# A change to a kernel

A Trainium2 kernel in raw Bass. Each change is traced through the code before it is run; then its result is given, and at the end why.

## The inputs

From the reference program:

~~~python
D_MODEL = 2048
BATCH = 1
SEQ = 256
DEPTH = 1
CHUNK = 64
Q_BLOCK = 128
SSM_WIDTH = 1024
SSM_GROUP = 16
SSM_GROUPS = SSM_WIDTH // SSM_GROUP
SSM_STATE = 64
ATTN_WIDTH = 1024
N_HEADS = 8
HEAD_DIM = ATTN_WIDTH // N_HEADS // 2
V_DIM = 2 * HEAD_DIM
IN_WIDTH = SSM_WIDTH + 3 * ATTN_WIDTH + 2 * D_MODEL
_FF_RAW = -(-8 * D_MODEL // 3)
D_FF = -(-_FF_RAW // 256) * 256
N_BUCKETS = 32
MAX_DISTANCE = 128
RMS_EPS = 1e-6
SUBLN_EPS = 1e-5
DEPTH_2 = 2
CONV_DIM = 512
CONV_K = 3
MLA_HEADS = 8
QK_NOPE = 128
QK_ROPE = 64
QK_HEAD = QK_NOPE + QK_ROPE
V_DIM_2 = 128
MLA_DIM = MLA_HEADS * V_DIM_2
Q_LORA = 512
KV_LORA = 256
ROPE_THETA = 10000.0
RWKV_HEADS = 8
RWKV_N = 64
RWKV_DIM = RWKV_HEADS * RWKV_N
DECAY_LORA = 64
A_LORA = 64
RWKV_SHIFT_SIZES = (RWKV_DIM, DECAY_LORA, RWKV_DIM, RWKV_DIM, A_LORA)
RWKV_SHIFT_DIM = 3 * RWKV_DIM + DECAY_LORA + A_LORA
RWKV_GN_EPS = 64e-5
MIX_DIM = CONV_DIM + MLA_DIM + RWKV_DIM
IN_TOTAL = sum(IN_SIZES)
LN_EPS = 1e-5
def setup_inputs(seed=0):
    out = dict(first_inputs(seed))
    for name, value in second_inputs(seed + 1).items():
        if name != "x":
            out[name + "_2"] = value
    return out
def setup_inputs(seed=0):
    import zlib
    import numpy as np
    out = dict(_drawn_inputs(seed))
    spreads = {}
    factors = {'norm1_w': 2.839,
     'lam_re': 64.0,
     'lam_im': 33.704,
     'log_step': 23.081,
     'ssm_b_re': 45.528,
     'ssm_b_im': 45.331,
     'ssm_c_re': 47.096,
     'ssm_c_im': 47.136,
     'b_glu': 8.0,
     'q_norm_w': 5.386,
     'k_norm_w': 5.582,
     'lambda_k1': 2.677,
     'lambda_k2': 4.225,
     'subln_w': 5.797,
     'norm2_w': 3.679,
     'q_norm_g_2': 8.0,
     'kv_norm_g_2': 8.0,
     'rwkv_w0_2': 3.111,
     'rwkv_w2_2': 5.172,
     'rwkv_k_k_2': 64.0,
     'rwkv_k_a_2': 5.894,
     'rwkv_gn_g_2': 46.576,
     'rwkv_gn_b_2': 48.081}
    for name, (base, spread) in spreads.items():
        noise = np.random.default_rng([zlib.crc32(name.encode()), seed]).standard_normal(out[name].shape)
        drawn = base * np.exp(spread * noise) if base else spread * noise
        out[name] = __import__('jax').numpy.asarray(drawn.astype(out[name].dtype))
    for name, factor in factors.items():
        out[name] = (out[name] * factor).astype(out[name].dtype)
    return out
~~~

## The kernel

This version passes the check below. Parts that the changes do not touch are left out, as marked.

~~~python
from contextlib import ExitStack
import numpy as np
import concourse.bass as bass
from concourse import mybir
F32 = mybir.dt.float32
F32R = mybir.dt.float32r
I32 = mybir.dt.int32
ALU = mybir.AluOpType
ACT = mybir.ActivationFunctionType
AXX = mybir.AxisListType.X
MUL, ADD, SUB, MAX = ALU.mult, ALU.add, ALU.subtract, ALU.max
T = 256
# ... lines 13 to 25 left out
MATS = ["ident", "flip", "bd", "ones", "si", "eye", "lv01", "lv23", "lv45", "zero", "causal", "rot"]
COLS = ["eps6", "eps5", "epsg", "halfpi", "sgn", "nsgn", "par0", "par1", "half0", "half1", "freq", "magic"]
# ... lines 28 to 30 left out
def constants():
    s, t = np.meshgrid(np.arange(128), np.arange(128), indexing="ij")
    row, low = s % 64, t % 64
    m = {
        "ident": s == t, "flip": s + t == 127, "bd": s // 64 == t // 64, "ones": s >= 0,
# ... lines 36 to 44 left out
    c = {
        "eps6": 1e-6 + 0.0 * p, "magic": MAGIC + 0.0 * p, "eps5": 1e-5 + 0.0 * p, "epsg": 64e-5 + 0.0 * p, "halfpi": np.pi / 2 + 0.0 * p,
# ... lines 47 to 56 left out
        self.at = {n: i + 1 for i, n in enumerate(names)}
    def __call__(self, name, turn=0):
        return self.sem, self.per * turn + self.at[name]
    def made(self, name, turn=0):
        self.made_so_far += 1
        assert self.made_so_far == self.per * turn + self.at[name], (name, turn)
        return self.sem
class Job:
    def __init__(self, name, W, pieces, KT, home, tokens=False, first=0, half=None):
        self.name, self.W, self.pieces, self.KT = name, W, pieces, KT
        self.home, self.tokens, self.first, self.half = home, tokens, first, half
        self.kind, self.layer = name.removeprefix("h_")[:-1], name[-1]
        self.deep = 2 if half is None else 4
class Pace:
    def __init__(self, ends):
        self.ends, self.t, self.due, self.cap = ends, 0, 0.0, 0
    def go(self, n):
        a, self.t = self.t, max(self.t, min(self.t + n, self.cap))
        return range(a, self.t)
    def share(self, w):
        self.due += w
        n = int(self.due + 1e-6)
        self.due -= n
# ... lines 80 to 85 stand in the diff
MLA_HEADS = ((0, 1, 4, 5), (3, 2, 7, 6))
DIFF_TURNS = (("S", 0), ("T", 0), ("OS", 0), ("T", 1), ("O", 1), ("N", 0),
              ("S", 2), ("T", 2), ("OS", 2), ("T", 3), ("O", 3), ("N", 1))
MLA_SHARE = {"S": 1.6, "T": 1, "O": 1}
MLA_TURNS = tuple((x, u) for u in range(4) for x in "STO")
RWKV_SHARES = [2, 2, 5, 1, 1.5, 1, 1.5, 1.5, 0.75] + [0.75, 0.25] * 4 + [0.75, 1.25] + [1, 1.5, 0.75, 0.75, 0.75, 1, 1.5, 1, 3]
def rwkv_turns():
# ... lines 93 to 105 left out
def program(nc, A, out, ctx):
    def sem(name):
        return ctx.enter_context(nc.semaphore(name))
    def marks(name, *names):
        return Marks(sem(name), *names)
# ... lines 111 to 114 left out
    B = [banks[:, 512 * i:512 * i + 512] for i in range(8)]
# ... lines 116 to 120 left out
    at = [0]
# ... lines 122 to 163 left out
    M = {k: cst[:, 128 * i:128 * i + 128] for i, k in enumerate(MATS[:4])}
    M.update({k: cst[:, NFIRST + 128 * i:NFIRST + 128 * i + 128] for i, k in enumerate(MATS[4:])})
    iota, reset = cst[:, 512:512 + T], cst[:, 512 + T:512 + 3 * T]
    K = {k: cst[:, 512 + 3 * T + i:512 + 3 * T + i + 1] for i, k in enumerate(COLS)}
    ident, eye, halves = M["ident"], M["eye"][:, 0:64], cst[:, 512 + 3 * T + COLS.index("half0"):512 + 3 * T + COLS.index("half0") + 2]
    two_blocks = NFIRST + 128 * (MATS.index("zero") - 4)
    MASK = cst[:, two_blocks:two_blocks + 256]
    LV = [M[f"lv{n // 2 * 2}{n // 2 * 2 + 1}"][:, 64 * (n % 2):64 * (n % 2) + 64] for n in range(6)]
# ... lines 172 to 180 left out
    sqr = [alloc(f"sqr{i}", 512) for i in range(2)]
    rsd = alloc("rsd", 256)
    lamc = alloc("lamc", 8)
    dg, ss, bns, mv, rs = rsd, alloc("ss", 8), alloc("bns", 48), alloc("mv", 8), alloc("rs", 8)
    PHASE = like_the_parts()
    at[0] = (ARENA - 384) // 8 * 8
# ... lines 187 to 189 left out
    def param(key, pieces):
# ... lines 191 to 197 left out
        PC[key] = nrow
        nrow += n
    def col(key, i=0):
        return pcol[:, PC[key] + i:PC[key] + i + 1]
# ... lines 202 to 214 left out
    for k, n, vec in (("w0", 4, A["rwkv_w0_2"]), ("a0", 4, A["rwkv_a0_2"]), ("kk", 4, A["rwkv_k_k_2"]),
                      ("ka", 4, A["rwkv_k_a_2"]), ("gng", 4, A["rwkv_gn_g_2"]), ("gnb", 4, A["rwkv_gn_b_2"]),
                      ("rk", 4, A["rwkv_r_k_2"].rearrange("l a b -> l (a b)")),
                      ("conv", 12, A["conv_w_2"].rearrange("l a b -> l (a b)")), ("qg", 4, A["q_norm_g_2"]),
                      ("kvg", 2, A["kv_norm_g_2"]), ("lng", 16, A["ln_g_2"]), ("lnb", 16, A["ln_b_2"])):
# ... lines 220 to 222 left out
    at[0] = PHASE
# ... lines 224 to 241 left out
    at[0] = UNITS
# ... lines 243 to 245 left out
    at[0] = SCR
# ... lines 247 to 251 left out
    DE = [(alloc(f"dE0{i}", 384), alloc(f"dE1{i}", 384), alloc(f"dpT{i}", 384), alloc(f"dst{i}", 16)) for i in range(2)]
    at[0] = QK
    YP = Pair("YP", 2048)
    at[0] = AFTER
# ... lines 256 to 259 left out
    at[0] = PHASE
    FF = Pair("FF", 44 * T)
    gt = [alloc(f"gt{i}", 512) for i in range(4)]
    at[0] = (ARENA - 1024) // 8 * 8
    ang, nn, cosT, sinT = alloc("ang", T), alloc("nn", T), alloc("cosT", T), alloc("sinT", T)
    at[0] = (ARENA - 1024) // 8 * 8
    csq = alloc("csq", 2 * T)
    at[0] = PHASE
# ... lines 268 to 272 left out
    ckv, cq = v3(alloc("ckv", 512), 2), v3(alloc("cq", 1024), 4)
# ... lines 274 to 293 left out
    at[0] = LAYER
    MXr, MXc = Pair("MXr", 1024), Pair("MXc", 1024)
    at[0] = LOCAL
# ... lines 297 to 300 left out
    ME = [(alloc(f"mP{i}", 384), alloc(f"mpT{i}", 384), alloc(f"mst{i}", 8)) for i in range(2)]
    OWN = like_the_parts()
    CQ, CK = Pair("CQ", 1024), Pair("CK", 512)
    at[0] = OWN
    MXa = Pair("MXa", 2048)
    at[0] = LOCAL
# ... lines 307 to 309 left out
    at[0] = OWN + 4096
    first_rows.append(alloc("first_rows1", 1024))
    assert at[0] <= ARENA - 1024
    at[0] = XX_AT
    g4, ends, crow = alloc("g4", 2048), alloc("ends", 8), place("crow", 512, F32R)[:, :]
# ... lines 315 to 340 left out
    for l in range(2):
        W, Wq, Wk = A["w_in_2"][l], A["w_uq_2"][l], A["w_ukv_2"][l]
        add(f"misc{l}", W, [(4416, 64), (5504, 64), (2816, 64), (2816, 64), (2560, 256)], 16, "VA")
        for name, c, home in (("rk", 4480, "V"), ("rv", 4992, "V"), ("rr", 3904, "V"), ("cq", 2048, "V"),
                              ("rg", 5568, "VA"), ("cc", 512, "V"), ("ch", 1024, "V"), ("cg", 1536, "VA"),
# ... lines 346 to 356 left out
        for c in range(4):
            add(f"xo{c}{l}", A["w_out_2"][l], [(512 * c, 512)], 16, "VV", first=12, tokens=True)
    STEP, PIECE, ENDS, OF, NA, NV, na, nv, filled = [], [], {}, {}, {}, {}, 0, 0, [0] * RAW
    wide_jobs, summed_jobs = 0, 0
    for i, j in enumerate(jobs):
        j.banks = (0, 1) if i % 2 == 0 else (2, 3)
        for m in range(0, j.KT, j.deep):
            k, p = (j.first + m) % j.KT, len(PIECE)
# ... lines 365 to 405 left out
    RSA, RSV = marks("rstd_a", "s"), marks("rstd_v", "r")
    NST, NHI, NLV = marks("n_st", "s"), marks("n_hi", "h"), marks("n_lo", "l")
# ... lines 408 to 424 left out
    HCA, HSV = marks("half_copy", "c"), marks("half_sum", "r")
    HALF, HLF = ("xo30", "xo31"), marks("half", "h")
    YSA, YSV, ASA, ASV = marks("y_hi", "h"), marks("y_lo", "l"), marks("a_hi", "h"), marks("a_lo", "l")
    GV, GA, YSL = marks("glu_v", "g"), marks("glu_hi", "h"), marks("glu_lo", "l")
    GSP, MTN, MSA, MSV = marks("m_p", "a"), marks("m_turn", "t"), marks("m_hi", "h"), marks("m_lo", "l")
    FTN, FSA, FSV = marks("f_turn", "t"), marks("f_hi", "h"), marks("f_lo", "l")
    ROV, ROA = marks("ang_v", "c", "f", "n1", "n2", "c1", "c2", "c3", "s", "m"), marks("ang_a", "sin", "abs", "cos")
# ... lines 432 to 438 stand in the diff
    MOE, MXA, MXV = marks("mo_v", "o"), marks("mo_hi", "h"), marks("mo_lo", "l")
    RT = [marks(f"rw_t{c}", "l1", "l2", "kk", "kr", "rk", "vt", "pb0", "pb1", "ta", "tb", "pk0", "pk1", "tk", "L0", "q",
                "p1", "xx1", "xt1", "p2", "xx2", "xt2", "p3", "xx3", "xt3", "p4", "xx4", "xt4", "p5", "xt5",
                "au0", "au1", "rf0", "rf1", "s0", "s1", "s2", "y0", "y1", "mean", "var", "vr") for c in range(2)]
    RV = [marks(f"rw_v{c}", "cum", "sg", "t1", "mx", "rt", "kp0", "kp", "kk", "kb", "rr", "bti", "bh", "rk", "bon",
                "pb0", "pb1", "la", "pk0", "pk1", "x0", "q", "xs", "xt1", "xt2", "xt3", "xt4", "xt5",
                "au1", "rp0", "ft0", "rp1", "ft1", "s0", "s1", "s2", "yc", "rv", "g1", "g2", "out") for c in range(2)]
# ... lines 446 to 448 left out
    NORM = {"cq0": (0, 2, 0), "ck0": (2, 1, 1), "cq1": (3, 2, 2), "ck1": (5, 1, 3)}
    def normed(key, m):
        return NLV("l", NORM[key][0] + m)
# ... lines 452 to 463 left out
    def _(e):
# ... lines 465 to 468 left out
        def weights(p):
            j, k, _, _ = PIECE[p]
# ... lines 471 to 473 left out
            dst, o = raw[r].rearrange("p (t c) -> p t c", t=j.deep), 0
            for c, w in j.pieces:
                src = j.W[128 * k:128 * k + 128 * j.deep, c:c + w].rearrange("(t p) c -> p t c", p=128)
                e.dma_start(dst[:, :, o:o + w], src).then_inc(s_raw[r], 16)
# ... lines 478 to 516 left out
    def _(e):
        at, taken = Pace(ENDS), {}
# ... lines 519 to 522 left out
        def mm(o, lhsT, rhs, start, stop):
            return e.matmul(o, lhsT, rhs, start=start, stop=stop, skip_group_check=True)
        def operand(j, k):
# ... lines 526 to 542 left out
            elif n == "pq" and k % 2 == 0:
                e.wait_ge(*normed(f"cq{l}", k // 2))
            elif n == "kn0" and k % 2 == 0:
                e.wait_ge(*normed(f"ck{l}", k // 2))
# ... lines 547 to 553 left out
        def moving(j, k):
# ... lines 555 to 563 left out
            if n[:2] in ("nq", "pq"):
                return CQ.tile(k)
            if n[:2] in ("kn", "vn"):
                return CK.tile(k)
# ... lines 568 to 570 left out
        def step(t):
            j, k, p, i, first = STEP[t]
            end, w = t + 1 == ENDS[j.name], wp[p % PARTS]
            if first:
# ... lines 575 to 591 left out
            elif j.half is not None:
                for kk in range(2):
                    xh, both_parts = XX.hi(256 * (k + kk), 256 * (k + kk) + 256), XX.tiles(k + kk)
                    for m in range(2):
                        b, c = B[j.banks[m]], (512 * i + 256 * kk + 128 * m, 512 * i + 256 * kk + 128 * m + 128)
                        if first and kk == 0:
# ... lines 598 to 602 left out
            elif j.tokens:
                for h in range(2):
                    (xh, xl), b, c = [x[:, 128 * h:128 * h + 128] for x in moving(j, k)], B[j.banks[h]], (512 * i, 512 * i + 512)
                    mm(b, xh, w.hi(*c), first, False)
                    mm(b, xh, w.lo(*c), False, False)
                    last = mm(b, xl, w.hi(*c), False, end)
            else:
                xh, xl = moving(j, k)
                for m in range(4):
                    d, c = B[j.banks[m // 2]][:, 256 * (m % 2):256 * (m % 2) + 256], (512 * i + 128 * m, 512 * i + 128 * m + 128)
                    mm(d, w.hi(*c), xh, first and m % 2 == 0, False)
                    mm(d, w.hi(*c), xl, False, False)
                    last = mm(d, w.lo(*c), xh, False, end)
            if i == 1:
                last.then_inc(s_mm, 1)
# ... lines 618 to 626 stand in the diff
            if stage == 0:
                e.wait_ge(s_x[g // 2], 32)
            elif stage < 3:
                e.wait_ge(*freed(f"{('wo', 'fd')[stage - 1]}{g // 2}", 1))
            else:
                e.wait_ge(*LX("x", 2 * (g // 2) + 1))
            for k in range(2):
# ... lines 634 to 657 left out
        def entered(stage):
            for g in range(10):
                if g < 8:
                    turned_x(stage, g)
                if stage == 0 and g == 9:
                    bank(6, *XR("r"))
                    e.wait_ge(*XD("d"))
                    mm(B[6][:, 0:256], M["ones"], dg, True, True).then_inc(XRP.made("p"), 1)
                if g > 1:
                    main(at.go(2))
# ... lines 668 to 683 left out
        for _ in range(5):
# ... lines 685 to 722 left out
        main(at.go(4))
# ... lines 724 to 749 left out
        def attended(b, V, h, pT, o, first, s):
            mm(B[b][:, o:o + 256], V[:, 0, 128 * h:128 * h + 128], pT[:, 0:256], first, False)
            mm(B[b][:, o + 128:o + 256], V[:, 1, 128 * h:128 * h + 128], pT[:, 256:384], False, True).then_inc(s, 1)
        for what, u in DIFF_TURNS:
            for c in range(2):
# ... lines 755 to 768 left out
                else:
# ... lines 770 to 772 left out
                    mm(B[4 + c], M["ones"], nrm[c][0], True, True).then_inc(ONP.made("n", p), 1)
                main(at.share(2.9))
        main(at.go(10))
        main(at.until("ga3"))
        at.limit("wo3")
        for c in range(4):
            main(at.until(f"ps{c}"))
            main(at.go(6))
            turned_m(c)
        for c in range(4):
# ... lines 783 to 785 left out
            main(at.go(6))
            turned_x(1, 2 * c)
            turned_x(1, 2 * c + 1)
        for c in range(11):
            main(at.until(f"fu{c}"))
            main(at.go(6))
            turned_f(c)
        for c in range(4):
# ... lines 794 to 796 left out
            main(at.go(6))
            turned_x(2, 2 * c)
            turned_x(2, 2 * c + 1)
        def r_stage(l, c, i):
# ... lines 801 to 803 left out
            PB, PK = X["PB"].rearrange("p (q n k s) -> p q n k s", q=2, n=4, k=3), q4(X["PK"])
# ... lines 805 to 835 left out
            def crossed(src, k0, k1):
                bank(a, *V_(k0, l))
                bank(b, *V_(k1, l))
                for n in range(4):
                    for h in range(2):
                        for q in range(2):
# ... lines 842 to 844 left out
                            if n == 3 and h == 1:
                                last.then_inc(P_.made((k0, k1)[q], l), 1)
            if i == 0:
# ... lines 848 to 852 left out
                for j in range(2):
                    for key, z, h in (("l1", a, half[0]), ("l2", b, half[1])):
                        w = 128 * (2 * c + j)
                        last = mm(B[z][:, 256 * j:256 * j + 256], w2a2[h, w:w + 128], wa[h, :], j == 0, j == 1)
                        if j:
                            last.then_inc(P_.made(key, l), 1)
# ... lines 859 to 866 left out
            elif i == 3:
                bank(a, *V_("bon", l))
                e.wait_ge(*V_("rk", l))
                mm(B[a], M["bd"], X["t0"], True, True).then_inc(P_.made("rk", l), 1)
# ... lines 871 to 986 left out
            elif i == 25:
                bank(a, *V_("yc", l))
                e.wait_ge(*A_("y1", l))
                mm(B[a], M["bd"], X["yo"], True, True).then_inc(P_.made("mean", l), 1)
# ... lines 991 to 997 left out
                by_channel(a, X["rv"]).then_inc(P_.made("vr", l), 1)
                main(at.until(f"rg{l}"))
        e.wait_ge(s_cst, 16)
        for l in range(2):
            at.limit(f"mg0{l}")
            main(at.until(f"rr{l}"))
            for c, i, w in rwkv_turns():
# ... lines 1005 to 1016 stand in the diff
            main(at.until(f"nq0{l}"))
            emptied(e, f"pq{l}")
            for i in range(3):
                n = 2 if i < 2 else 1
                x = pair(qp, i) if i < 2 else kpe
                bank(4 + i, *RV_("a", 3 * l + i))
                mm(B[4 + i][:, 0:256 * n], M["rot"], x, True, True).then_inc(RPE.made("r", 3 * l + i), 1)
# ... lines 1024 to 1026 left out
            for what, u in MLA_TURNS:
                for c in range(2):
                    h, k = MLA_HEADS[c][u], 8 * l + 2 * u + c
                    P, pT, _ = ME[c]
                    if what == "S" and c == 0:
                        two = [(B[4 + i], MLA_HEADS[i][u], slice(64 * (MLA_HEADS[i][u] % 2), 64 * (MLA_HEADS[i][u] % 2) + 64)) for i in range(2)]
                        e.wait_ge(*RV_("d", 3 * l + 2))
                        for i, (b, g, _) in enumerate(two):
# ... lines 1035 to 1075 left out
    def _(e):
        at = Pace(ENDS)
        tt, ts, stt = e.tensor_tensor, e.tensor_scalar, e.scalar_tensor_tensor
        def least(d, x, y, scale, m):
            return e.tensor_tensor_reduce(d, x, y, scale, 3.0e38, ADD, ALU.min, m)
# ... lines 1081 to 1086 left out
        def evac_half(j):
# ... lines 1088 to 1090 left out
            if n in ("cq", "cc", "cg", "rg", "mg0", "mg1"):
                x = {"cq": cq, "cc": cu, "cg": cu, "rg": rg}[n] if n[:2] != "mg" else mg
# ... lines 1093 to 1095 left out
            S = pair(cy, h) if n == "ch" else sqr[j.summed % 2]
            tt(v2(S), v2(S), rest, ADD).then_inc(s_evV, 1)
            if n in ("rk", "rv", "rr"):
                z = ("rk", "rv", "rr").index(n)
                dst, key, o = ((kx, "muk", 4), (vx, "muv", 8), (rx, "mu", 0))[z]
                turn = 3 * l + z
                e.wait_ge(s_evV, j.freed[0][1])
                for q in range(2):
                    m = 2 * h + q
                    ts(dst[:, m, :], S[:, 256 * q:256 * q + 256], omu[:, 16 * l + o + m:16 * l + o + m + 1],
                       None, MUL).then_inc(SH.made("abcd"[m], turn), 1)
                for q in range(2):
                    m = 2 * h + q
                    e.wait_ge(*SH("abcd"[m], turn))
                    last = stt(out=dst[:, m, 1:256], in0=S[:, 256 * q:256 * q + 255], scalar=col(f"{key}{l}", m),
                               in1=dst[:, m, 1:256], op0=MUL, op1=ADD)
# ... lines 1112 to 1132 left out
        def evac(j):
# ... lines 1134 to 1139 left out
            if n == "u":
                e.wait_ge(*XR("r"))
                for i in range(2):
                    tt(uT[:, 4 * int(l) + 2 * i:4 * int(l) + 2 * i + 2, :], v3(b[i], 2), wide3(rsd, 2, 256), MUL).then_inc(s_evV, 1)
# ... lines 1144 to 1206 left out
                        e.wait_ge(s_lg[c], 16)
                        tt(x, x, lng[:, 512 * c:512 * c + 512], MUL).then_inc(LXG.made("g", 2 * c + i), 1)
        def main(steps):
            for t in steps:
                j, _, p, i, _ = STEP[t]
                if i:
                    if p + 3 < NP and not (t + 1 == ENDS[j.name] and j.name == "xo30"):
# ... lines 1214 to 1224 stand in the diff
            for i in range(n + 1):
                if i < n:
                    if i > 1:
# ... lines 1228 to 1234 stand in the diff
                    e.wait_ge(*NHI("h", first + m))
                    lo(dst.lo(512 * m, 512 * m + 512), sqr[m % 2], dst.hi_f(512 * m, 512 * m + 512)).then_inc(NLV.made("l", first + m), 1)
                if i > 1:
                    main(at.go(2))
        at.limit("gs2")
        def roots(stage):
            e.wait_ge(*XQ("q", 8 * stage + 7))
            e.tensor_reduce(rs[:, 0:2], v3(ss, 2), AXX, ADD).then_inc(XS.made("s", stage), 1)
            e.wait_ge(*XA("s", stage))
            e.reciprocal(rs[:, 2:4], rs[:, 2:4]).then_inc(XD.made("r", stage), 1)
# ... lines 1245 to 1249 left out
        def rest_of_x(stage, g):
# ... lines 1251 to 1257 left out
            else:
                last = lo(XX.lo(w.start, w.stop), v2(b if stage == 2 else sqr[g % 2]), XX.hi_f(w.start, w.stop))
# ... lines 1260 to 1264 left out
        for g in range(10):
# ... lines 1266 to 1273 left out
            if g > 1:
                main(at.go(2))
# ... lines 1276 to 1322 left out
        e.reciprocal(den, den).then_inc(SV.made("rd"), 1)
# ... lines 1324 to 1359 left out
        for d, x in zip(BP, (m3, m4)):
            for q in range(2):
                last = ts(b3(d)[:, :, 16 * q:16 * q + 16], b3(x), K[f"half{q}"], None, MUL)
# ... lines 1363 to 1377 left out
        for t in range(16):
            u, (zi_, p_) = sets[t % 2], turns[t % 4]
            frames = lambda key: v3(u[key], 2).unsqueeze(2).broadcast_to([128, 2, 2, 256])
# ... lines 1381 to 1401 left out
            elif t == 13:
                e.wait_ge(*DQ("s"))
                e.reciprocal(qkn, qkn).then_inc(DR.made("c"), 1)
# ... lines 1405 to 1419 left out
        main(at.go(4))
# ... lines 1421 to 1433 left out
        def d_scores(c, u):
            h, k = HEADS[c][u], 2 * u + c
            E0, E1, _, st = DE[c]
# ... lines 1437 to 1445 left out
            for m in range(2):
                sm = st[:, 4 * m + 2:4 * m + 4]
                e.wait_ge(*EXP(f"e{m}", k))
                e.reciprocal(sm, sm).then_inc(DS.made(f"rc{m}", k), 1)
# ... lines 1450 to 1461 left out
        for what, u in DIFF_TURNS:
            for c in range(2):
# ... lines 1464 to 1467 left out
                elif what == "N":
# ... lines 1469 to 1471 left out
                    e.reciprocal(sd, sd).then_inc(ONV.made("r", p), 1)
# ... lines 1473 to 1479 left out
        main(at.go(10))
# ... lines 1481 to 1486 left out
        for c in range(4):
            main(at.until(f"ps{c}"))
            main(at.go(6))
# ... lines 1490 to 1492 left out
        for c in range(4):
# ... lines 1494 to 1496 left out
            main(at.go(6))
# ... lines 1498 to 1501 left out
        def gated(c):
            main(at.until(f"fu{c}"))
            main(at.go(6))
# ... lines 1505 to 1510 left out
        main(at.go(4))
# ... lines 1512 to 1514 left out
        ts(ang, ang, K["freq"], None, MUL).then_inc(ROV.made("f"), 1)
# ... lines 1516 to 1528 left out
        for c in range(4):
# ... lines 1530 to 1532 left out
            main(at.go(6))
            rest_of_x(2, 2 * c)
            rest_of_x(2, 2 * c + 1)
        def r_stage(l, c, i):
# ... lines 1537 to 1539 left out
            PB, PK = X["PB"].rearrange("p (q n k s) -> p q n k s", q=2, n=4, k=3), q4(X["PK"])
            rc, kc, vc = pair(rx, c), pair(kx, c), pair(vx, c)
            def own(x, key, j):
                return x[:, 256 * j:256 * j + 256], col(f"{key}{l}", 2 * c + j)
            if i == 1:
# ... lines 1545 to 1552 left out
                e.reciprocal(X["rn"], X["rn"]).then_inc(V_.made("rt", l), 1)
# ... lines 1554 to 1579 left out
            elif i in (4, 6):
                k, D = ("pb", PB[:, :, :, 0:2, :]) if i == 4 else ("pk", PK)
                for q, z in ((0, a), (1, b)):
                    d = D[:, q].rearrange("p n k s -> p n (k s)") if i == 4 else D[:, q]
                    e.wait_ge(*P_(f"{k}{q}", l))
                    tt(d, n4(z), wide3(M["si"], 4, 128), MUL).then_inc(V_.made(f"{k}{q}", l), 1)
# ... lines 1586 to 1624 left out
            elif i == 26:
                e.wait_ge(*A_("sd", l))
                e.reciprocal(X["rv"], X["rv"]).then_inc(V_.made("rv", l), 1)
# ... lines 1628 to 1641 left out
                tt(pair(mixT, 6 + c), X["yo"], pair(rg, c), MUL).then_inc(V_.made("out", l), 1)
        e.wait_ge(s_cst, 16)
        for l in range(2):
            at.limit(f"mg0{l}")
            main(at.until(f"rr{l}"))
            e.wait_ge(*HSV("r", OF[f"rr{l}"].summed))
            e.wait_ge(s_kept, 16 * (l + 1))
# ... lines 1649 to 1661 stand in the diff
            for i in range(3):
                n, turn = 2 if i < 2 else 1, 3 * l + i
                d = pair(qp, i) if i < 2 else kp2
                w3 = lambda a: a.rearrange("p (n t) -> p n t", n=n)
                e.wait_ge(*RPE("r", turn))
                if i:
                    e.wait_ge(*RV_("d", turn - 1))
# ... lines 1669 to 1678 left out
            def highest(c, u):
                k, b, (P, _, st) = 8 * l + 2 * u + c, B[4 + c], ME[c]
# ... lines 1681 to 1683 left out
                least(P[:, 0:128], b[:, 0:128], M["causal"], -sc, st[:, 0:1])
                least(P[:, 128:384], b[:, 128:384], MASK, -sc, st[:, 1:2]).then_inc(MX.made("mx", k), 1)
            def divided(c, u):
                k, (P, _, st) = 8 * l + 2 * u + c, ME[c]
                e.wait_ge(*MEX("e", k))
                e.reciprocal(st[:, 2:4], st[:, 2:4]).then_inc(MS.made("rc", k), 1)
# ... lines 1690 to 1721 left out
            if l:
                main(at.until("xo11"))
                main(at.go(4))
# ... lines 1725 to 1735 left out
            e.reciprocal(rs[:, 4:6], rs[:, 4:6]).then_inc(LNR.made("r", l), 1)
            e.wait_ge(*LNR("r", l))
            if l == 0:
                at.limit("mg01")
                for g in range(10):
# ... lines 1741 to 1750 left out
                    if g > 1:
                        main(at.go(2))
        e.wait_ge(*FIN("one"))
        stt(out=ends[:, 0:2], in0=v3(mv[:, 0:4], 2)[:, :, 0], scalar=-1.0, in1=rs[:, 4:6], op0=MUL, op1=MUL).then_inc(FIN.made("f"), 1)
        e.wait_ge(*FIN("f"))
        e.tensor_copy(endc[:, :, :, 0], ends[:, 0:2].unsqueeze(1).broadcast_to([128, 2, 2])).then_inc(FIN.made("h"), 1)
        e.wait_ge(*FIN("h"))
        tt(endc[:, 0, :, 2], ends[:, 0:2], endc[:, 0, :, 0].bitcast(F32), SUB).then_inc(FIN.made("c"), 1)
# ... lines 1759 to 1772 left out
    def _(e):
        at = Pace(ENDS)
        def act(o, x, func, bias=0.0, scale=1.0):
            return e.activation(o, x, func, bias=bias, scale=scale)
# ... lines 1777 to 1784 left out
        def squares(stage, at_, i, x):
# ... lines 1786 to 1788 left out
            e.activation(sqr[i % 2], x, ACT.Square, bias=0.0, scale=1.0, accum_out=ss[:, at_:at_ + 1]).then_inc(XQ.made("q", n), 1)
        def roots(stage):
            e.wait_ge(*XS("s", stage))
            act(rs[:, 2:4], rs[:, 0:2], ACT.Sqrt, bias=K["eps6"], scale=1.0 / 2048).then_inc(XA.made("s", stage), 1)
        def rounded_x(stage, g):
            n, b, w = 8 * stage + g, B[4 + g % 4], slice(512 * g, 512 * g + 512)
            e.wait_ge(*XTR("t", n))
            if stage < 2:
                for k in range(2):
                    last = act(XX.hi(512 * g + 256 * k, 512 * g + 256 * k + 256), b[:, 256 * k:256 * k + 256], ACT.Identity,
                               scale=col(("norm1", "norm2")[stage], 2 * g + k))
            elif stage == 2:
                last = hi(XX.hi(w.start, w.stop), v2(b))
            else:
                if g > 1:
                    e.wait_ge(*NL("l", n - 2))
                for k in range(2):
                    last = act(sqr[g % 2][:, 256 * k:256 * k + 256], b[:, 256 * k:256 * k + 256], ACT.Identity, bias=col("lnb0", 2 * g + k),
                               scale=col("lng0", 2 * g + k))
                last.then_inc(LY.made("y", g), 1)
                e.wait_ge(*LY("y", g))
                last = hi(XX.hi(w.start, w.stop), v2(sqr[g % 2]))
            last.then_inc(NH.made("h", n), 1)
        def evac_half(j):
            n, l, h = j.kind, int(j.layer), j.half
            e.wait_ge(*over(j.name))
            if n in ("rk", "rv", "rr", "ch", "cb"):
                d = pair(cy, h) if n == "ch" else sqr[j.summed % 2]
# ... lines 1817 to 1820 left out
                elif n == "cb":
                    e.wait_ge(*normed(f"ck{l}", 0))
            else:
                x = {"cq": cq, "cc": cu, "cg": cu, "rg": rg}[n] if n[:2] != "mg" else mg
                d = pair(x, 2 * int(n[2]) + h if n[:2] == "mg" else h)
                if n == "cg":
                    e.wait_ge(*CH("c", 4 * l + 3))
            act(v2(d), both(j.banks[0], 0), ACT.Copy).then_inc(HCA.made("c", j.turn), 1)
            if n in ("rg", "cg", "mg0", "mg1"):
# ... lines 1830 to 1834 left out
        def evac(j):
# ... lines 1836 to 1845 left out
            elif n in ("q", "k"):
                for i in range(2):
# ... lines 1848 to 1851 left out
                    for h in range(8):
                        w = slice(64 * h, 64 * h + 64)
                        last = e.activation(sqr[i][:, w], b[i][:, w], ACT.Square, bias=0.0, scale=1.0, accum_out=qkn[:, 8 * m + h:8 * m + h + 1])
                    last.then_inc(DA.made("q", turn), 1)
                    act(qk_block(m), b[i], ACT.Copy).then_inc(s_evA, 1)
            elif n == "v":
                c = int(l)
                e.wait_ge(*XD("r"))
                act(vM[:, 0, 512 * c:512 * c + 512], b[0], ACT.Identity, scale=rs[:, 2:3]).then_inc(s_evA, 1)
# ... lines 1861 to 1863 left out
            elif n in ("gs", "ga"):
                e.wait_ge(*XD("r"))
                for i in range(2):
                    d = pair(sgs(int(l)), i) if n == "gs" else pair(sga, 2 * int(l) + i)
                    act(d, b[i], ACT.Sigmoid, scale=rs[:, 2 + i:3 + i]).then_inc(s_evA, 1)
            elif n == "glu":
                c = int(l)
                for i in range(2):
# ... lines 1872 to 1874 left out
                    act(sig[i][:, 0:256], b[i][:, 0:256], ACT.Sigmoid, bias=col("bglu", 2 * m))
                    act(sig[i][:, 256:512], b[i][:, 256:512], ACT.Sigmoid, bias=col("bglu", 2 * m + 1)).then_inc(s_evA, 1)
# ... lines 1877 to 1883 left out
            elif n[:2] == "fg":
# ... lines 1885 to 1888 left out
                for i in range(2):
                    act(gt[2 * (c % 2) + i], b[i], ACT.Silu, scale=rs[:, 2 + i:3 + i]).then_inc(s_evA, 1)
            elif n == "misc":
                e.wait_ge(*MV("w2", int(l)))
                act(wa[0:64, :], wa[0:64, :], ACT.Tanh).then_inc(MA.made("t", int(l)), 1)
                act(flat(ckv), b[1], ACT.Copy).then_inc(s_evA, 1)
        def main(steps):
            for t in steps:
                j, _, p, i, _ = STEP[t]
                if i:
                    if p + 3 < NP:
# ... lines 1900 to 1912 stand in the diff
            for i in range(n + 1):
                if i:
                    m = i - 1
                    e.wait_ge(*NST("s", first + m))
                    hi(dst.hi(512 * m, 512 * m + 512), sqr[m % 2]).then_inc(NHI.made("h", first + m), 1)
                if i > 1:
                    main(at.go(2))
# ... lines 1920 to 1922 left out
        e.preload_act_table(ACT.Sqrt)
        at.limit("gs2")
        e.wait_ge(*PCV("c1"))
        for g in range(10):
# ... lines 1927 to 1939 left out
            else:
                e.wait_ge(*XRP("p"))
                act(rsd, B[6][:, 0:256], ACT.Copy).then_inc(XR.made("r"), 1)
            if g > 1:
                main(at.go(2))
# ... lines 1945 to 1958 left out
        act(sn, f, ACT.Sin, scale=TWOPI)
        e.wait_ge(*SA("fa"))
        act(cs, fa, ACT.Sin, scale=-TWOPI, bias=K["halfpi"]).then_inc(SA.made("cs"), 1)
        for _ in range(4):
            main(at.share(1.95))
        main(at.until("u1"))
        def angle(t):
# ... lines 1966 to 1968 left out
            for k in range(2):
                act(u["si"][:, 256 * k:256 * k + 256], iota, ACT.Identity, scale=f[:, 2 * t + k:2 * t + k + 1])
            for k in range(2):
                last = act(u["fr"][:, 256 * k:256 * k + 256], iota, ACT.Identity, scale=f[:, 2 * t + k:2 * t + k + 1], bias=K["magic"])
            last.then_inc(TA.made("p", t), 1)
        def turn(t):
            u = sets[t % 2]
            e.wait_ge(*TU("st", t))
            act(u["si"], u["fr"], ACT.Sin, scale=-TWOPI)
# ... lines 1978 to 1981 left out
            act(u["co"], u["fr"], ACT.Sin, scale=-TWOPI, bias=K["halfpi"]).then_inc(TA.made("co", t), 1)
        def s_weights(i):
# ... lines 1984 to 1989 left out
            act(ct[:, 256:384], B[7][:, 256:384], ACT.Copy, scale=-1.0).then_inc(WT.made("w", i), 1)
# ... lines 1991 to 1994 left out
        for t in range(16):
# ... lines 1996 to 2002 left out
            if t == 12:
                e.wait_ge(*DR("x"))
                act(qkn, qkn, ACT.Sqrt, bias=K["eps6"], scale=1.0 / 64).then_inc(DQ.made("s"), 1)
            main(at.share(4.3))
        main(at.go(4))
# ... lines 2008 to 2010 left out
        for m in range(8):
            main(at.share(1.75))
            e.wait_ge(*DB("t", m))
            act(qk_block(m), B[4 + m % 4], ACT.Identity, scale=col("qw" if m < 4 else "kw")).then_inc(DC.made("c", m), 1)
        e.wait_ge(*YV("y", 7))
        act(flat(yT), flat(yT), ACT.Gelu_apprx_tanh).then_inc(GEL.made("g"), 1)
        def d_scores(c, u):
            k = 2 * u + c
            st = DE[c][3]
            for m in range(2):
                mx, sm, E = st[:, 4 * m:4 * m + 2], st[:, 4 * m + 2:4 * m + 4], DE[c][m]
                e.wait_ge(*DS(f"mx{m}", k))
                e.activation(E[:, 0:128], E[:, 0:128], ACT.Exp, bias=mx[:, 0:1], scale=-1.0, accum_out=sm[:, 0:1])
                e.activation(E[:, 128:384], E[:, 128:384], ACT.Exp, bias=mx[:, 1:2], scale=-1.0,
                             accum_out=sm[:, 1:2]).then_inc(EXP.made(f"e{m}", k), 1)
        for what, u in DIFF_TURNS:
            for c in range(2):
# ... lines 2028 to 2038 left out
                else:
                    p = 2 * u + c
                    e.wait_ge(*ONP("n", p))
                    act(nrm[c][1], B[4 + c], ACT.Sqrt, bias=K["eps5"], scale=1.0 / 128).then_inc(OSD.made("s", p), 1)
# ... lines 2043 to 2047 left out
        main(at.go(10))
# ... lines 2049 to 2053 left out
        for c in range(4):
            main(at.until(f"ps{c}"))
            main(at.go(6))
# ... lines 2057 to 2059 left out
        for c in range(4):
# ... lines 2061 to 2063 left out
            main(at.go(6))
# ... lines 2065 to 2068 left out
        def gated(c):
            main(at.until(f"fu{c}"))
            main(at.go(6))
# ... lines 2072 to 2077 left out
        main(at.go(4))
        e.wait_ge(*ROV("m"))
        act(sinT, ang, ACT.Sin, scale=TWOPI).then_inc(ROA.made("sin"), 1)
        act(nn, ang, ACT.Abs).then_inc(ROA.made("abs"), 1)
        e.wait_ge(*ROA("abs"))
        act(cosT, nn, ACT.Sin, scale=-TWOPI, bias=K["halfpi"]).then_inc(ROA.made("cos"), 1)
        for c in range(2, 11):
            gated(c)
        for c in range(4):
# ... lines 2087 to 2089 left out
            main(at.go(6))
            rounded_x(2, 2 * c)
            rounded_x(2, 2 * c + 1)
        def r_stage(l, c, i):
            X, a, b = RB[c], B[4 + 2 * c], B[5 + 2 * c]
            P_, V_, A_, G_ = RT[c], RV[c], RA[c], RG[c]
            if i == 0:
                for key, z, s, bias in (("l1", a, "sg", "w0"), ("l2", b, "a", "a0")):
                    e.wait_ge(*P_(key, l))
                    for j in range(2):
                        w = slice(256 * j, 256 * j + 256)
                        last = act(X[s][:, w], z[:, w], ACT.Sigmoid, bias=col(f"{bias}{l}", 2 * c + j))
                    last.then_inc(A_.made(s, l), 1)
            elif i == 1:
                e.wait_ge(*P_("kk", l))
                act(X["rn"], a[:, 0:8], ACT.Sqrt).then_inc(A_.made("n", l), 1)
            elif i == 2:
                e.wait_ge(*V_("t1", l))
                act(X["sg"], X["sg"], ACT.Exp, scale=DECAY).then_inc(A_.made("em", l), 1)
                act(X["t1"], X["t1"], ACT.Exp, scale=DECAY).then_inc(A_.made("ec", l), 1)
                act(X["wc"], flat(n8(X["cum"])[:, :, 63:64]), ACT.Exp, scale=DECAY)
                act(X["y"], X["cum"], ACT.Exp, scale=DECAY).then_inc(A_.made("ew", l), 1)
                e.wait_ge(*A_("ew", l))
                act(X["cum"], X["cum"], ACT.Exp, scale=-DECAY).then_inc(A_.made("ei", l), 1)
# ... lines 2114 to 2117 left out
            elif i == 5:
# ... lines 2119 to 2123 left out
                PB = X["PB"].rearrange("p (q n k s) -> p n q k s", q=2, n=4, k=3)
# ... lines 2125 to 2141 left out
            elif i == 26:
                e.wait_ge(*P_("var", l))
                act(X["rv"], b[:, 0:8], ACT.Sqrt, bias=K["epsg"], scale=1.0 / 64).then_inc(A_.made("sd", l), 1)
            elif i == 27:
                main(at.until(f"rg{l}"))
        for l in range(2):
            at.limit(f"mg0{l}")
            main(at.until(f"rr{l}"))
            for c, i, w in rwkv_turns():
                if c == 0 and i == 0:
                    e.wait_ge(s_kept, 16 * (l + 1))
                r_stage(l, c, i)
                if c and i == 24:
                    e.wait_ge(*freed(f"cq{l}", 1))
                    e.wait_ge(*ROA("cos"))
                    e.wait_ge(*HSV("r", OF[f"rr{l}"].summed))
                    act(sqr[0], pair(cq, 0), ACT.Square).then_inc(CQA.made("q0", l), 1)
# ... lines 2159 to 2171 stand in the diff
                hi(MXr.hi(512 * i, 512 * i + 512), pair(mixT, 6 + i)).then_inc(RXA.made("h", 2 * l + i), 1)
            main(at.until(f"vn1{l}"))
            main(at.share(2))
            def high_o(c, u):
                i = MLA_HEADS[c][u] // 2
                e.wait_ge(*MOE("o", 4 * l + i))
                e.wait_ge(*over(f"vn1{l}"))
                hi(MXa.hi(512 * i, 512 * i + 512), pair(mixT, 2 + i)).then_inc(MXA.made("h", 4 * l + i), 1)
            for what, u in MLA_TURNS:
                for c in range(2):
                    k, (P, pT, st) = 8 * l + 2 * u + c, ME[c]
                    if what == "S":
                        e.wait_ge(*MX("mx", k))
                        e.activation(P[:, 0:128], P[:, 0:128], ACT.Exp, bias=st[:, 0:1], scale=-1.0, accum_out=st[:, 2:3])
                        e.activation(P[:, 128:384], P[:, 128:384], ACT.Exp, bias=st[:, 1:2], scale=-1.0,
# ... lines 2187 to 2206 left out
            e.preload_act_table(ACT.Sqrt)
            main(at.until(f"xo3{l}"))
            e.wait_ge(*LNR("m", l))
            act(rs[:, 4:6], v3(mv[:, 0:4], 2)[:, :, 1], ACT.Sqrt, bias=K["eps5"], scale=1.0).then_inc(LNA.made("s", l), 1)
            if l == 0:
                at.limit("mg01")
                for g in range(10):
                    if g < 8:
                        rounded_x(3, g)
                    if g > 1:
                        main(at.go(2))
# ... lines 2218 to 2220 left out
    def _(e):
        at = Pace(ENDS)
        tt = e.tensor_tensor
        def main(steps):
            for t in steps:
                j = STEP[t][0]
                if t + 1 < ENDS[j.name]:
                    continue
                n, l = j.name[:-1], j.name[-1]
                if n == "ps":
                    c = int(l)
                    for i in range(2):
                        m = 2 * c + i
                        e.wait_ge(s_evV, j.freed[i][1])
                        tt(pair(sgs(c), i), pair(sgs(c), i), pair(sga, m), ADD).then_inc(GSP.made("a", m), 1)
                elif j.kind == "cg":
                    i = j.half
                    e.wait_ge(s_evA, j.gated)
                    tt(pair(cy, i), pair(cy, i), pair(cu, i), MUL).then_inc(CG.made("g", 2 * int(l) + i), 1)
# ... lines 2240 to 2250 left out
        for q in range(2):
            w = slice(64 * q, 64 * q + 64)
            e.tensor_scalar(X1[:, :, w], X1[:, :, w], K[f"par{q}"], None, MUL)
            last = e.tensor_scalar(X2[:, :, w], X2[:, :, w], K[f"par{q}"], -1.0, MUL, MUL)
# ... lines 2255 to 2281 left out
        main(at.go(10))
# ... lines 2283 to 2333 left out
            elif i == 27:
                main(at.until(f"rg{l}"))
        e.wait_ge(s_cst, 16)
        for l in range(2):
            at.limit(f"mg0{l}")
            main(at.until(f"rr{l}"))
            e.wait_ge(s_kept, 16 * (l + 1))
# ... lines 2341 to 2346 stand in the diff
            e.wait_ge(s_fence, 6 + 3 * l)
            at.limit(f"cb{l}")
            main(at.until(f"vn1{l}"))
            e.wait_ge(*ROA("cos"))
            emptied(e, f"pq{l}")
            for i in range(3):
                n, turn = 2 if i < 2 else 1, 3 * l + i
# ... lines 2354 to 2417 left out
~~~

## The check

Each version is built for the chip and then run in the instruction-level simulator with its race detector on. The run must end, and the outputs must be finite and agree with the reference within bounds. A version can fail by a data race, a semaphore race, a deadlock, NaN or inf, wrong values, a read of memory that it has not written, or a refusal by the build. The simulator fills memory that was never written with NaN and refuses most reads of bytes that still belong to an earlier tile. The race detector takes semaphore waits and drains, with what follows from them, as order. Queue order serves between TensorE's matmuls and transposes, except in the row-tile case below; on another engine it does not order a compute instruction's write after an earlier compute instruction's read, whatever the distance. It also counts as data races, when nothing orders them, two engines on one PSUM bank and 32-partition quadrant, reads included; two matmuls from different row tiles of one tiling mode into one bank and quadrant; and two Pool instructions in which different Q7 cores both read or both write the same 16 partitions, the cores being counted from each operand's start partition. A wait on an engine's compute instruction covers its earlier compute instructions. Most reads of SBUF or PSUM bytes last written under another tensor's name are refused, padding included.

## Change 1, to the kernel above

~~~diff
--- before.py
+++ after.py
@@ -80,6 +80,8 @@
         return self.go(n)
     def until(self, name):
         return self.go(max(self.ends[name] - self.t, 0))
+    def within(self, name, n):
+        return self.go(max(min(n, self.ends[name] - self.t), 0))
     def limit(self, name):
         self.cap, self.due = self.ends[name], 0.0
 HEADS = ((0, 1, 4, 5), (2, 3, 6, 7))
@@ -432,7 +434,7 @@
     MV, MA = marks("misc_v", "w1", "w2"), marks("misc_a", "t")
     SH, CH, CG = marks("shift", "a", "b", "c", "d"), marks("conv", "a", "b", "c"), marks("cgate", "g")
     BXA, BXV, RXA, RXV = marks("c_hi", "h"), marks("c_lo", "l"), marks("r_hi", "h"), marks("r_lo", "l")
-    CQA, CQP = marks("c_sq", "q0", "q1", "k0"), marks("c_sum", "q", "k")
+    CQA, CQS, CQP = marks("c_sq", "q0", "q1", "k0"), marks("c_half", "t", "q", "k"), marks("c_sum", "q", "k")
     RPE, RV_, RPO = marks("rope_t", "r"), marks("rope_v", "a", "d"), marks("rope_p", "c")
     MSC, MEX, MTR, MPT, MOV = marks("msc", "s"), marks("mexp", "e"), marks("mtr", "t"), marks("mpT", "p"), marks("mpv", "o")
     MX, MS = marks("msoft_x", "mx"), marks("msoft", "rc", "p")
@@ -618,9 +620,6 @@
         def main(steps):
             for t in steps:
                 step(t)
-        def ones(b, x, first, last):
-            mm(B[b][:, 0:256], M["ones"], x[:, 0:256], first, False)
-            return mm(B[b][:, 0:256], M["ones"], x[:, 256:512], False, last)
         def turned_x(stage, g):
             b, n = 4 + g % 4, 8 * stage + g
             bank(b, *(LY("y", g) if stage == 3 else NL("l", n)))
@@ -1005,12 +1004,11 @@
                 r_stage(l, c, i)
                 main(at.share(w))
             bank(4, *RSA("s", NORM[f"cq{l}"][2]))
-            e.wait_ge(*CQA("q1", l))
-            ones(4, sqr[0], True, False)
-            ones(4, sqr[1], False, True).then_inc(CQP.made("q", l), 1)
+            e.wait_ge(*CQS("q", l))
+            mm(B[4][:, 0:256], M["ones"], sqr[0][:, 0:256], True, True).then_inc(CQP.made("q", l), 1)
             bank(5, *RSA("s", NORM[f"ck{l}"][2]))
-            e.wait_ge(*CQA("k0", l))
-            ones(5, csq, True, True).then_inc(CQP.made("k", l), 1)
+            e.wait_ge(*CQS("k", l))
+            mm(B[5][:, 0:256], M["ones"], csq[:, 0:256], True, True).then_inc(CQP.made("k", l), 1)
             main(at.until(f"cg{l}"))
             main(at.go(6))
             at.limit(f"cb{l}")
@@ -1214,11 +1212,15 @@
                         split(p + 3)
                     if t + 1 == ENDS[j.name]:
                         evac(j)
-        def norm(key, x, wkey, dst, fence=0):
+        def inverse(key, r):
+            ev = NORM[key][2]
+            e.wait_ge(*RSA("s", ev))
+            e.reciprocal(r, r).then_inc(RSV.made("r", ev), 1)
+        def norm(key, x, r, wkey, dst, fence=0):
             first, n, ev = NORM[key]
-            e.wait_ge(*RSA("s", ev))
-            e.reciprocal(rsd[:, 0:256], rsd[:, 0:256]).then_inc(RSV.made("r", ev), 1)
             e.wait_ge(*RSV("r", ev))
+            if first:
+                e.wait_ge(*NLV("l", first - 1))
             if fence:
                 e.drain().then_inc(s_fence, 1)
                 e.wait_ge(s_fence, fence)
@@ -1228,7 +1230,7 @@
                         e.wait_ge(*normed(key, i - 2))
                     for k in (2 * i, 2 * i + 1):
                         last = stt(out=sqr[i % 2][:, 256 * (k % 2):256 * (k % 2) + 256], in0=x[:, k, :], scalar=col(wkey, k),
-                                   in1=rsd[:, 0:256], op0=MUL, op1=MUL)
+                                   in1=r, op0=MUL, op1=MUL)
                     last.then_inc(NST.made("s", first + i), 1)
                 if i:
                     m = i - 1
@@ -1649,13 +1651,16 @@
             for c, i, w in rwkv_turns():
                 r_stage(l, c, i)
                 main(at.share(w))
+            main(at.within(f"cg{l}", 2))
+            inverse(f"cq{l}", rsd[:, 0:256])
+            main(at.within(f"cg{l}", 2))
+            inverse(f"ck{l}", csq[:, 0:256])
             main(at.until(f"cg{l}"))
             main(at.go(2))
-            e.wait_ge(*CQP("k", l))
             e.wait_ge(s_evV, NV[f"cq{l}"])
-            norm(f"cq{l}", cq, f"qg{l}", CQ, 6 + 3 * l)
+            norm(f"cq{l}", cq, rsd[:, 0:256], f"qg{l}", CQ, 6 + 3 * l)
             main(at.go(2))
-            norm(f"ck{l}", ckv, f"kvg{l}", CK)
+            norm(f"ck{l}", ckv, csq[:, 0:256], f"kvg{l}", CK)
             at.limit(f"cb{l}")
             main(at.until(f"nq0{l}"))
             e.wait_ge(*ROA("cos"))
@@ -1900,13 +1905,13 @@
                         split(p + 3)
                     if t + 1 == ENDS[j.name]:
                         evac(j)
-        def root(b, D, eps, ev):
-            act(rsd[:, 0:256], B[b][:, 0:256], ACT.Sqrt, bias=eps, scale=1.0 / D).then_inc(RSA.made("s", ev), 1)
-        def norm(key, b, D, dst, fence=0):
-            first, n, ev = NORM[key]
-            if first:
-                e.wait_ge(*NST("s", first - 1))
-            root(b, D, K["eps6"], ev)
+        def root(key, b, D, r):
+            first, _, ev = NORM[key]
+            if first > 2:
+                e.wait_ge(*NST("s", 2))
+            act(r, B[b][:, 0:256], ACT.Sqrt, bias=K["eps6"], scale=1.0 / D).then_inc(RSA.made("s", ev), 1)
+        def norm(key, dst, fence=0):
+            first, n, _ = NORM[key]
             if fence:
                 e.drain().then_inc(s_fence, 1)
                 e.wait_ge(s_fence, fence)
@@ -2159,13 +2164,15 @@
                     act(sqr[1], pair(cq, 1), ACT.Square).then_inc(CQA.made("q1", l), 1)
                     act(csq, flat(ckv), ACT.Square).then_inc(CQA.made("k0", l), 1)
                 main(at.share(w))
+            e.wait_ge(*CQP("q", l))
+            root(f"cq{l}", 4, 512.0, rsd[:, 0:256])
+            e.wait_ge(*CQP("k", l))
+            root(f"ck{l}", 5, 256.0, csq[:, 0:256])
             main(at.until(f"cg{l}"))
             main(at.go(2))
-            e.wait_ge(*CQP("q", l))
-            norm(f"cq{l}", 4, 512.0, CQ, 6 + 3 * l)
+            norm(f"cq{l}", CQ, 6 + 3 * l)
             main(at.go(2))
-            e.wait_ge(*CQP("k", l))
-            norm(f"ck{l}", 5, 256.0, CK)
+            norm(f"ck{l}", CK)
             at.limit(f"cb{l}")
             main(at.until(f"kn1{l}"))
             for i in range(2):
@@ -2341,6 +2348,13 @@
             e.wait_ge(*HSV("r", OF[f"rk{l}"].summed))
             for c, i, w in rwkv_turns():
                 r_stage(l, c, i)
+                if c and i == 24:
+                    e.wait_ge(*CQA("q1", l))
+                    tt(sqr[0], sqr[0], sqr[1], ADD).then_inc(CQS.made("t", l), 1)
+                    e.wait_ge(*CQS("t", l))
+                    tt(sqr[0][:, 0:256], sqr[0][:, 0:256], sqr[0][:, 256:512], ADD).then_inc(CQS.made("q", l), 1)
+                    e.wait_ge(*CQA("k0", l))
+                    tt(csq[:, 0:256], csq[:, 0:256], csq[:, 256:512], ADD).then_inc(CQS.made("k", l), 1)
                 main(at.share(w))
             main(at.until(f"cg{l}"))
             e.drain().then_inc(s_fence, 1)
~~~

### Trace

1. Hunks in order.
 - `Pace.within` is new: a `go` bounded by both `n` and `ends[name]`.
 - Marks `CQS` = `marks("c_half", "t", "q", "k")`: one more semaphore, three marks per layer.
 - PE: helper `ones` goes; two single matmuls on `sqr[0][:, 0:256]` and `csq[:, 0:256]` into banks 4 and 5.
 - DVE: `inverse` is split out of `norm`; `norm` takes `r` and waits on `NLV`; the `stt` reads `in1=r`.
 - DVE caller: two `within` calls and two `inverse` calls before `until(cg)`; the direct wait on `CQP("k")` goes.
 - Act: `root` takes its destination and waits `NST("s", 2)` if `first > 2`; both roots move before `until(cg)`.
 - Pool: three in-place adds on `sqr[0]` (one reading `sqr[1]`) and `csq` at turn c=1, i=24.

2. Mark counts. `CQS` has per=3. Layer 0 makes t=1, q=2, k=3; layer 1 makes 4, 5, 6, in that program order on Pool alone, so the assertion in `made` holds. `RSA` is made with ev 0, 1 in layer 0 and 2, 3 in layer 1, in order, and `RSV` likewise. Nothing else increments them in the printed lines.

3. Arithmetic. Act writes squares of `pair(cq, 0)` (tiles 0, 1) into `sqr[0]` and of `pair(cq, 1)` (tiles 2, 3) into `sqr[1]`. The first add leaves [t0+t2, t1+t3]; the second folds the halves into columns 0:256, which is the sum of all four tiles. `csq` holds two tiles, folded once. The ones matmul with start and stop True then gives the same column sum as the old four and two matmuls. Scales 1/512 and 1/256 are kept. Values agree up to fp32 rounding.

4. Pool adds: legality and order. Operands are SBUF tensors on 128 partitions from partition 0, with no PSUM. The Trainium skill's GPSIMD page warns that consecutive Pool instructions are no barrier between cores; here each core stays on its own partitions, and `e.wait_ge(*CQS("t", l))` stands between the first add and the second, which overwrites what the first read. RAW from Act: `CQA("q1")` covers q0 too, and `CQA("k0")` precedes the `csq` add. Closed.

5. Can Pool's new wait at (1, 24) make a cycle? Act issues q0, q1, k0 right after its own `r_stage(1, 24)`, behind waits on `freed(cq, 1)`, `ROA("cos")` and `HSV` for `rr`. Those come from DVE, Act and PE work paced by the same turns, at or before (1, 24). Pool's printed work after that point includes the later turns, the `cg` gate and its fence drain, whose consumers come later still. The hidden stage bodies could hold a dependence of stage 24 on a later Pool stage, but no printed line shows one. No cycle is found.

6. PE to Act to DVE cycle. At the end of its turns PE waits `CQS("q")`, issues its matmul, waits `CQS("k")`, issues the other, then goes to `until(cg)`. Act ends its turns at the same pace position, waits `CQP("q")`, roots, waits `CQP("k")`, roots, then resumes `main`. Neither root waits on a DVE step ahead of that position: for layer 1 `NST("s", 2)` was made in layer 0.
 DVE runs up to two steps before `inverse(cq)` and up to two before `inverse(ck)`. These need PE steps and Act copies beyond the turns, and both engines reach them without any `RSV`. So if DVE stalls inside `within`, Act and PE still advance. Could PE starve for DVE's parts while DVE waits in `inverse`? `inverse` waits only for RSA, which needs PE's two matmuls, both issued before those later steps. Closed.
 `within` never passes `ends[cg]`, so the following `until` and `go(2)` end where they did before.

7. `rsd` and `csq` lifetimes. Act's `root(cq0)` writes `rsd`; its earlier DVE reader was the `u` evacuation, long before the DVE `HSV` increment that Act waited on at (1, 24). In layer 1 `rsd` is rewritten after `NST("s", 2)`, value 3, which covers all layer 0 `stt` reads of both `rsd` and `csq`.
 `root(ck)` writes `csq[:, 0:256]` after `CQP("k")`, thus after PE's read, which followed Pool's add. Layer 1's Square into `csq`: Act in its layer 0 `norm` waited `NST("s", 2)`, so the DVE read is past.

8. `csq` lies at ARENA-1024 for 512 columns, over `ang` and `nn`. Their last reader is the cos activation, and Act waits `ROA("cos")` before the Square. `csq` now lives until the `ck` norm rather than until `CQP("k")`. Does another buffer fill those bytes meanwhile? `first_rows1` is asserted to end by ARENA-1024, and the copies up to `cg` go to `cq`, `cu`, `cy`, `rg`; these already run beside the turns. The addresses of a few buffers are in left-out lines; no printed line shows an overlap. All `csq` reads use its own name.

9. `sqr` reuse by DVE in the `cq` norm. It writes `sqr[0]` and `sqr[1]` after `RSV("r", ev)`, behind RSA, `CQP("q")` and `CQS("q")`; that covers PE's read and Pool's reads of both buffers. The `ck` norm writes `sqr[0]` after `NLV("l", first - 1)`: value index 1 in layer 0 and 4 in layer 1, past the `lo` reads; Act's `hi` reads are covered by the `NHI` waits. For `cq1` it is index 2, made in layer 0. `cb`, the later user of `sqr`, has Act wait `normed(ck, 0)`. Closed.

10. The removed DVE wait on `CQP("k")`. It had put PE's reads of the RWKV buffers before writes of CQ over them. DVE now waits RSA for ck in `inverse(ck)`, and Act waited `CQP("k")` before that root; both precede the fence and every CQ write. Act waits directly. The fence still takes one drain from each engine, at the same thresholds 6 and 9. PE's work ahead of the k matmul is therefore complete for both writers. Closed.

11. PSUM. Banks 4 and 5 are taken through `bank(4, *RSA(...))` and `bank(5, *RSA(...))`; Act reads after CQP. Main steps use banks 0 to 3. The next user waits via `bank(4 + i, ...)`. The Trainium skill's PSUM page makes any two engines on one bank and quadrant a collision, and these marks keep them apart. Whether `ones` or the old `root` has a caller in left-out lines cannot be read; the only printed callers were replaced.

12. Forecast. No fault follows from the printed lines. The riskiest new access is Pool's in-place sum on `sqr[0]` and `csq` with DVE's later reuse; `RSV("r", ev)`, behind RSA, CQP and CQS, closes it, and the `NST("s", 2)` wait closes the second layer. What remains is in hidden stage bodies and buffer addresses. A pass is expected.

Verdict before the run: it passes the check (chance of passing: 87 in 100).

### Result

The version passed the check.

## Why change 1 passed

A near version deadlocked:

~~~text
DeadlockException: Deadlock detected!
simulate(): machine quiescent with 49 timeline(s) still parked — deadlock:
  core 0 I-15269: parked on SemWait { wait: SyncWait { sync_type: semaphore, id: 135, ant_name: Some("s_lo"), wait_mode: sem_ge_imm, wait_value: Some(675), wait_reg: None }, receive_overhead_ns: 29 }
  core 0 I-15287: 
~~~

From that version to this one:

~~~diff
--- before.py
+++ after.py
@@ -1909,5 +1909,5 @@
             first, _, ev = NORM[key]
             if first > 2:
-                e.wait_ge(*NST("s", first - 1))
+                e.wait_ge(*NST("s", 2))
             act(r, B[b][:, 0:256], ACT.Sqrt, bias=K["eps6"], scale=1.0 / D).then_inc(RSA.made("s", ev), 1)
         def norm(key, dst, fence=0):
~~~

The riskiest place is the second layer, where both roots now run before either norm. `NORM` gives `ck1` a first index of 5 and an event of 3. On the vector engine, `inverse` for `ck1` waits for `RSA` event 3, and only after it comes the `cq1` norm that makes `NST` indices 3 and 4. The scalar engine makes event 3 in `root`, so that root may wait only for marks made earlier. `e.wait_ge(*NST("s", 2))` does so: index 2 comes from layer 0's `ck0` norm, and it also covers that layer's reads of `rsd` and `csq`.

The near version waited for `first - 1`. For `cq1` that is also 2, but for `ck1` it is 4. The scalar engine then waits for the `cq1` norm, while on the vector engine that norm is queued behind the `inverse` that needs the root: a cycle. The message names `s_lo` with value 675, not this pair. That parked wait is likely downstream, since the stalled vector engine stops splitting weights. The one differing line fixes the cause. The rule is the code's own: a wait must not need an instruction queued behind one that depends on it.

In the kernel before the change the `first - 1` wait was safe, because root and norm of each key went together.

On a chip. No chip run of this version is shown, and a pass in the simulator leaves that open.

The trace in hindsight. The forecast was right. Step 6 decided it: "for layer 1 `NST("s", 2)` was made in layer 0". Step 7 supplied the other half, that value 3 covers the layer 0 reads.

Step 10 is false in "one drain from each engine". The threshold rises by 3 per layer, and the printed drains stand on three engines: vector, scalar and Pool.

Step 10 also guessed which buffers CQ overlays. Steps 5 and 8 rested on left-out stage bodies and addresses. For this version under the simulator, the pass settles those doubts: no cycle through the Pool adds at stage 24 and no conflict over the longer-lived `csq`.

To carry over. When per-key steps are regrouped so that all roots precede all norms, recompute every reuse wait indexed by the key: one that names the preceding norm may now point at work queued behind its own consumer.
